# A change to a kernel

A Trainium2 kernel in raw Bass. Each change is traced through the code before it is run; then its result is given, and at the end why.

## The inputs

From the reference program:

~~~python
D_MODEL = 1024
BATCH = 1
SEQ = 1024
DEPTH = 2
DEC_BATCH = 8
DEC_SEQ = 8
PAST_LEN = 1024
PAGE_SIZE = 128
RWKV_HEAD = 64
RWKV_HEADS = D_MODEL // RWKV_HEAD
DECAY_LORA = 64
ICL_LORA = 64
GN_EPS = 64e-5
ATT_HEAD_DIM = 64
ATT_HEADS = D_MODEL // ATT_HEAD_DIM
ATT_KV_HEADS = 4
ATT_GROUP = ATT_HEADS // ATT_KV_HEADS
WINDOW = 128
BLOCK = WINDOW
ATT_SCALE = ATT_HEAD_DIM ** -0.5
NEG = -1e30
N_A = (DEPTH + 1) // 2
N_B = DEPTH // 2
ALPHA = (2 * DEPTH) ** 0.25
BETA = (8 * DEPTH) ** -0.25
LN_EPS = 1e-5
kernel_name = 'rwkv7_swa_sink_alibi_deepnorm_step'
_drawn_inputs = setup_inputs
def setup_inputs(seed: int = 0) -> dict:
    key = jax.random.key(seed)
    ks = jax.random.split(key, 26)
    f32 = jnp.float32
    D, H, N = D_MODEL, RWKV_HEADS, RWKV_HEAD
    HQ, HKV = ATT_HEADS * ATT_HEAD_DIM, ATT_KV_HEADS * ATT_HEAD_DIM
    wb = min(WINDOW, PAST_LEN)
    nrm = lambda k, shape, s: s * jax.random.normal(k, shape, f32)
    att_cols = jnp.concatenate([jnp.ones((HQ + HKV,), f32), jnp.full((HKV,), BETA, f32), jnp.ones((HQ,), f32)])
    return {
        'x_prompt': nrm(ks[0], (BATCH, SEQ, D), 1.0),
        'x_sample': nrm(ks[1], (DEC_BATCH, DEC_SEQ, D), 1.0),
        'state_wkv': nrm(ks[2], (N_A, DEC_BATCH, H, N, N), 0.3),
        'state_shift': nrm(ks[3], (N_A, DEC_BATCH, D), 1.0),
        'cache_win_k': nrm(ks[4], (N_B, DEC_BATCH, wb, ATT_KV_HEADS, ATT_HEAD_DIM), 1.0),
        'cache_win_v': nrm(ks[5], (N_B, DEC_BATCH, wb, ATT_KV_HEADS, ATT_HEAD_DIM), 1.0),
        'ln_g': 1.0 + nrm(ks[6], (DEPTH, D), 0.05),
        'ln_b': nrm(ks[7], (DEPTH, D), 0.02),
        'rwkv_mu': jax.random.uniform(ks[8], (N_A, 6, D), f32),
        'rwkv_w_in': nrm(ks[9], (N_A, 4, D, D), D ** -0.5) * jnp.array([1.0, 1.0, BETA, 1.0], f32)[None, :, None, None],
        'rwkv_w0': jax.random.uniform(ks[10], (N_A, D), f32, -6.0, 1.0),
        'rwkv_w1': nrm(ks[11], (N_A, D, DECAY_LORA), D ** -0.5),
        'rwkv_w2': nrm(ks[12], (N_A, DECAY_LORA, D), 0.5 * DECAY_LORA ** -0.5),
        'rwkv_a0': nrm(ks[13], (N_A, D), 0.3),
        'rwkv_a1': nrm(ks[14], (N_A, D, ICL_LORA), D ** -0.5),
        'rwkv_a2': nrm(ks[15], (N_A, ICL_LORA, D), 0.5 * ICL_LORA ** -0.5),
        'rwkv_k_k': 0.85 + nrm(ks[16], (N_A, D), 0.05),
        'rwkv_k_a': 1.0 + nrm(ks[17], (N_A, D), 0.05),
        'rwkv_r_k': nrm(ks[18], (N_A, H, N), 0.1),
        'rwkv_gn_g': 1.0 + nrm(ks[19], (N_A, D), 0.05),
        'rwkv_gn_b': nrm(ks[20], (N_A, D), 0.02),
        'rwkv_w_out': nrm(ks[21], (N_A, D, D), BETA * D ** -0.5),
        'att_w_in': nrm(ks[22], (N_B, D, 2 * HQ + 2 * HKV), D ** -0.5) * att_cols,
        'att_sinks': nrm(ks[23], (N_B, ATT_HEADS), 1.0),
        'att_w_out': nrm(ks[24], (N_B, HQ, D), BETA * HQ ** -0.5),
    }
def setup_inputs(seed=0):
    import zlib
    import numpy as np
    out = dict(_drawn_inputs(seed))
    spreads = {}
    factors = {'rwkv_r_k': 3.05, 'rwkv_gn_g': 6.909, 'rwkv_gn_b': 26.897, 'att_sinks': 63.059}
    for name, (base, spread) in spreads.items():
        noise = np.random.default_rng([zlib.crc32(name.encode()), seed]).standard_normal(out[name].shape)
        drawn = base * np.exp(spread * noise) if base else spread * noise
        out[name] = __import__('jax').numpy.asarray(drawn.astype(out[name].dtype))
    for name, factor in factors.items():
        out[name] = (out[name] * factor).astype(out[name].dtype)
    return out
~~~

## The kernel

This version passes the check below. Parts that the changes do not touch are left out, as marked.

~~~python
from contextlib import ExitStack
import numpy as np
import concourse.bass as bass
from concourse import mybir
F32 = mybir.dt.float32
F32R = mybir.dt.float32r
ALU = mybir.AluOpType
ACT = mybir.ActivationFunctionType
AX = mybir.AxisListType.X
D = 1024
DT = D // 128
SEQ, NB, NT = 1024, 8, 8
N = SEQ + NB * NT
TILES = SEQ // 128
H, HD = 16, 64
C = 64
KVH, G = 4, 4
WIN = 128
DECAY = -float(np.exp(-0.5))
ALPHA = 4.0 ** 0.25
SCALE = HD ** -0.5
LN_EPS, GN_EPS = 1e-5, 64e-5
PARTS = ((0, 364), (364, 364), (728, 360))
# ... lines 24 to 26 left out
class Tensors:
    def __init__(self, nc, stage, group=None):
        self.nc, self.stage, self.stack, self.sems = nc, stage, ExitStack(), []
        self.group = group
    def __enter__(self):
        return self
    def __exit__(self, *e):
        if self.group is not None:
            self.group.sems += self.sems
        elif self.sems:
            self.nc.clear_and_free_semaphores(self.sems)
            self.nc.all_engine_barrier()
        self.stack.close()
    def sb(self, name, *shape, dtype=F32):
        return self.stack.enter_context(self.nc.sbuf_tensor(f"{self.stage}_{name}", list(shape), dtype))
    def ps(self, name, *shape):
        return self.stack.enter_context(self.nc.psum_tensor(f"{self.stage}_{name}", list(shape), F32))
    def sem(self, name):
        self.sems.append(self.nc.alloc_semaphore(f"{self.stage}_{name}"))
        return self.sems[-1]
# ... lines 47 to 53 left out
def mixed_projections(nc, group, a, scr, keep, outp):
    with Tensors(nc, "mix", group) as m:
        mu, rest_mu, w0, a0 = m.sb("mu", 128, 6, DT), m.sb("rest_mu", 128, 6, DT), m.sb("w0", 128, DT), m.sb("a0", 128, DT)
        k_k, k_a, r_k = m.sb("k_k", 128, DT), m.sb("k_a", 128, DT), m.sb("r_k", 128, DT)
        headsum, headpick, ident, tiny = m.sb("headsum", 128, 128), m.sb("headpick", 128, 2), m.sb("ident", 128, 128), m.sb("tiny", 128, 1)
        lora2 = m.sb("lora2", 128, 2, 2, 128)
        wt, out = m.sb("wt", 128, 2, DT, 128), m.sb("out", 128, 2, N)
        w_high, w_low = (m.sb(x, 128, 2, DT, 128, dtype=F32R) for x in ("w_high", "w_low"))
        high, low = (m.sb(x, 128, DT, N, dtype=F32R) for x in ("high", "low"))
# ... lines 63 to 72 left out
        acc = m.ps("acc", 128, 2, 3, 512)
# ... lines 74 to 76 left out
        w_loaded, l_loaded, r_stored, g_stored, v_stored = ([m.sem(f"{x}{s}") for s in range(2)] for x in (
            "w_loaded", "l_loaded", "r_stored", "g_stored", "v_stored"))
        scaled, mixed, rounded, split, freed = (m.sem(x) for x in ("scaled", "mixed", "rounded", "split", "freed"))
        w_rounded, w_copied, w_split, acc_made, evacuated = (m.sem(x) for x in ("w_rounded", "w_copied", "w_split", "acc_made", "evacuated"))
        v_turned, v_kept, hid_acc, hid_made = (m.sem(x) for x in ("v_turned", "v_kept", "hid_acc", "hid_made"))
# ... lines 82 to 85 left out
        vec, bonused, dotted, dots_kept = (m.sem(x) for x in ("vec", "bonused", "dotted", "dots_kept"))
        r_loaded, early_stored, late_stored, reset_loaded, shift_copied = (m.sem(x) for x in (
            "r_loaded", "early_stored", "late_stored", "reset_loaded", "shift_copied"))
        V, R, K, G_ = range(4)
        JOBS = 4 * DT
# ... lines 91 to 94 left out
        VEC = 8
# ... lines 96 to 189 left out
            def _(pool):
                for j in range(DT):
                    pool.wait_ge(decayed, 3 * j + 1)
                    prompt, sample = both(decay[:, j % 2, 1])
                    pool.memset(prompt.rearrange("p (c t) -> p c t", t=C)[:, :, 0:1], 1.0).then_inc(ones_set, 1)
                    pool.memset(sample[:, :, 0:1], 1.0).then_inc(ones_set, 1)
# ... lines 196 to 576 left out
def store_tiles(eng, dram, j, row, stored):
    tiles = dram.shape[2]
    eng.dma_start(dram[0:TILES].rearrange("t p j n -> p t j n")[:, :, j, :],
                  row[:, 0:SEQ].rearrange("p (t n) -> p t n", t=TILES)).then_inc(stored, 16)
    eng.dma_start(dram[TILES, :, j, 0:NB * NT], row[:, SEQ:N]).then_inc(stored, 16)
def delta_rule(nc, group, a, scr, keep, outp, ahead):
    with Tensors(nc, "delta", group) as m:
        kr, bk = m.sb("kr", 128, 4, 2, DT, 64), m.sb("bk", 128, 2, 2, DT, 64)
        grams = m.sb("grams", 128, 3, DT, 4, 64)
        v_rows = m.sb("v_rows", 128, 3, DT, 64)
# ... lines 587 to 596 left out
        gate, gated = m.sb("gate", 128, 2, DT, 64), m.sb("gated", 128, 2, DT, 64)
# ... lines 598 to 600 left out
        block_ones, ident, unit64 = m.sb("block_ones", 128, 128), m.sb("ident", 128, 128), m.sb("unit64", 128, 64)
# ... lines 602 to 610 left out
        consts_loaded, zeroed = m.sem("consts_loaded"), m.sem("zeroed")
# ... lines 612 to 622 left out
        bonus_made, y_made, normed, y_squared, y_rooted, y_turned, y_gated = (m.sem(x) for x in (
            "bonus_made", "y_made", "normed", "y_squared", "y_rooted", "y_turned", "y_gated"))
# ... lines 625 to 628 left out
        NORM, SOLVE = 7, 15
# ... lines 630 to 1147 left out
def three_passes(pe, out, w_high, w_low, r_high, r_low, columns):
    for d in range(DT):
        for k, (w, r) in enumerate(((w_high, r_high), (w_high, r_low), (w_low, r_high))):
            mm = pe.matmul(out, w[:, d, :], r[:, d, columns], start=d == 0 and k == 0, stop=d == DT - 1 and k == 2)
    return mm
HALF = D // 2
ROW_TILES = TILES + 1
# ... lines 1155 to 1158 left out
def project_and_norm(nc, group, a, stage, weights, layer, x, parts, w, w_raw, w_raw_loaded, lines, y_tiles, x_rows, o, store, follow):
    with Tensors(nc, stage, group) as m:
        high, low = parts
        work, gain, shift, ident = lines["work"], lines["gain"], lines["shift"], lines["ident"]
        sums, less_mean, squares, root, scale = (m.sb(x, 128, ROW_TILES) for x in ("sums", "less_mean", "squares", "root", "scale"))
        eps = m.sb("eps", 128, 1)
        acc = [m.ps(f"acc{k}", 128, 512) for k in range(4)]
        turn = [m.ps(f"turn{k}", 128, 512) for k in range(4)]
# ... lines 1167 to 1169 left out
        w_high, w_low, r_high, r_low = (m.sem(x) for x in ("w_high", "w_low", "r_high", "r_low"))
        acc_made, added, summed, centred, squared, rooted, inverted, gained, normed = (m.sem(x) for x in (
            "acc_made", "added", "summed", "centred", "squared", "rooted", "inverted", "gained", "normed"))
        turned, high_kept, low_kept, stored = (m.sem(x) for x in ("turned", "high_kept", "low_kept", "stored"))
        with nc.Block() as block:
            @block.sync
            def _(sp):
# ... lines 1177 to 1181 left out
                def load_x(k):
                    half, part = k // 3, k % 3
# ... lines 1184 to 1206 left out
                if follow is not None:
                    sp.wait_ge(acc_made, ROW_TILES)
                    follow["load_first"](sp)
                    sp.wait_ge(acc_made, 2 * ROW_TILES)
                    sp.wait_ge(normed, ROW_TILES)
                    follow["sync"](sp)
                if store is not None:
                    for t in range(ROW_TILES):
                        sp.wait_ge(normed, t + 1)
                        store(sp, t, stored)
                    sp.wait_ge(stored, 16 * ROW_TILES)
# ... lines 1218 to 1223 stand in the diff
                    n = ROW_TILES * half + t
                    if half == 0:
                        pe.wait_ge(r_high, t + 1)
                    if n >= 4:
                        pe.wait_ge(added, n - 3)
                    for k, (part, weight) in enumerate(((high, 0), (low, 0), (high, 1))):
                        if half == 0 and k == 1:
                            pe.wait_ge(r_low, t + 1)
# ... lines 1232 to 1255 left out
                if follow is not None:
                    banks = (acc[2], acc[0], acc[1]), (acc[3], turn[2], turn[3])
                    def between(k):
                        if k < 2:
                            turn_rows(TILES - 1 + k)
# ... lines 1261 to 1267 stand in the diff
                    act.wait_ge(w_raw_loaded, 16 * (half + 1))
                    for d in tiles:
                        act.activation(w[half][0][:, d, :], w_raw[:, d, :], ACT.Copy).then_inc(w_high, 1)
                def round_tokens(t):
                    if y_tiles is not None:
                        act.wait_ge(y_loaded[t % 2], 16 * (t // 2 + 1))
                        n = 128 if t < TILES else NB * NT
# ... lines 1275 to 1306 left out
                act.wait_ge(r_low, ROW_TILES)
                act.wait_ge(eps_set, 1)
                for t in range(ROW_TILES):
                    sum_row(t)
                    if follow is not None and t >= 2:
                        keep_high(t - 2)
                    square_row(t)
# ... lines 1314 to 1320 stand in the diff
                    for d in tiles:
                        dve.wait_ge(w_high, DT * half + d + 1)
                        dve.tensor_tensor(w[half][1][:, d, :], w_raw[:, d, :], w[half][0][:, d, :].bitcast(F32), ALU.subtract).then_inc(w_low, 1)
                def rest_of_tokens(t):
                    dve.wait_ge(r_high, t + 1)
                    if y_tiles is not None:
                        n = 128 if t < TILES else NB * NT
# ... lines 1328 to 1369 left out
                for t in range(ROW_TILES):
                    add_rows(1, t)
                    centre_row(t)
                    if follow is not None and t >= 2:
                        keep_low(t - 2)
                    scale_row(t)
                    if follow is not None and t in (4, 6):
                        follow["split_first"](dve, t // 2 - 2)
# ... lines 1378 to 1392 stand in the diff
            sp.dma_start(wt[:, s], a["w_att"][s]).then_inc(w_loaded[s], 16)
# ... lines 1394 to 1403 stand in the diff
        dve.tensor_copy(w_high[:, s], wt[:, s]).then_inc(w_rounded, 1)
        dve.wait_ge(w_rounded, job + s + 1)
# ... lines 1406 to 1456 stand in the diff
        pv = m.ps("pv", 128, 2, 512)
        loaded = [m.sem(f"loaded{i}") for i in range(2)]
        keys_loaded = [m.sem(f"keys_loaded{i}") for i in range(2)]
        gate_loaded = [m.sem(f"gate_loaded{i}") for i in range(2)]
        v_turned, v_kept = m.sem("v_turned"), m.sem("v_kept")
# ... lines 1462 to 1468 stand in the diff
            return 128 * len(blocks(t))
        PLACE = (0, 1, 2, 3, 1, 2, 3, 1)
        with nc.Block() as block:
            @block.sync
            def _(sp):
                def load_keys(block, place, done):
                    for e in range(2):
                        for h in range(2):
                            dst = keys[64 * h:64 * h + 64, :, 128 * place:128 * place + 128].rearrange("p (i e) k -> p i e k", e=2)
                            sp.dma_start(dst[:, :, e, :], scr["ak"][block, 64 * e:64 * e + 64, :, :]).then_inc(done, 16)
                for t in range(TILES):
                    slot = t % 2
                    if t >= 2:
                        sp.wait_ge(scored, 4 * (t - 1))
                        sp.wait_ge(v_turned, t - 1)
                    sp.dma_start(q_in[:, slot], scr["aq"][t]).then_inc(loaded[slot], 16)
                    if t and PLACE[t] <= PLACE[t - 1]:
                        load_keys(t - 1, PLACE[t] - 1, keys_loaded[t % 2])
                    load_keys(t, PLACE[t], keys_loaded[t % 2])
                    sp.dma_start(v_in[:, slot], scr["av"][t]).then_inc(loaded[slot], 16)
                    if t >= 2:
# ... lines 1490 to 1511 stand in the diff
                def turn_probs(b, g):
                    pe.wait_ge(normed, 16 * b + 4 * g + 4)
                    if b or g:
                        pe.wait_ge(p_kept, 4 * b + g)
                    if g == 0:
                        pe.wait_ge(v_kept, b + 1)
                    for s in range(len(blocks(b))):
                        for h in range(4):
                            mm = pe.transpose(turn[:, s, 128 * h:128 * h + 128], score[:, b % 2, 4 * g + h, 128 * s:128 * s + 128], ident[:])
                    mm.then_inc(p_turned, 1)
# ... lines 1522 to 1530 left out
                def values(b, i):
                    pe.wait_ge(p_kept, 4 * b + 2 * i + 2)
                    if b:
                        pe.wait_ge(gated, 8 * (b - 1) + 4 * i + 4)
                    for s, k in enumerate(blocks(b)):
                        for e in range(2):
                            g = 2 * i + e
                            mm = pe.matmul(pv[64 * e:64 * e + 64, i, :], v_rows[:, k % 2, 64 * g:64 * g + 64], prob_t[:, g, s, :],
                                           start=s == 0, stop=k == b)
                    mm.then_inc(mixed, 1)
# ... lines 1541 to 1559 left out
            def _(act):
# ... lines 1561 to 1567 left out
                def raise_group(t, g):
                    act.wait_ge(lowered, 4 * t + g + 1)
                    for h in range(4 * g, 4 * g + 4):
                        act.activation(score[:, t % 2, h, 0:width(t)], score[:, t % 2, h, 0:width(t)], ACT.Exp, bias=low[:, h:h + 1],
                                       accum_out=sums[:, h:h + 1]).then_inc(raised, 1)
# ... lines 1573 to 1588 left out
            def _(dve):
# ... lines 1590 to 1622 left out
                for t in range(TILES):
                    if t >= 2:
                        dve.wait_ge(p_turned, 4 * (t - 1))
                    for g in range(KVH):
                        bias_group(t, g)
                        if g:
                            norm_group(t, g - 1)
                        if t and g % 2:
# ... lines 1631 to 1769 stand in the diff
    "gn_g": (128, DT, 64), "gn_b": (128, DT, 64), "s_sample": (128, DT, NB, 64), "w_out": (2, 128, DT, HALF),
    "ln_g": (2, 128, D), "ln_b": (2, 128, D), "x_rows": (N, D), "w_att": (20, 128, DT, 128), "w_att_out": (2, 128, DT, HALF),
    "sink": (128, H), "sink_sample": (128, 1), "k_cache": (128, NB, 2, WIN), "v_cache": (128, NB, 256),
}
_OUTS = {
    "y": (N, D), "wkv_prompt": (128, DT, 64), "wkv_sample": (128, DT, NB, 64), "shift": (NB + 1, D),
    "k_prompt": (128, 2, 128), "v_prompt": (128, 2, 128), "k_sample": (128, NB, 2, WIN), "v_sample": (WIN, NB, 256),
}
def constants():
# ... lines 1779 to 1781 left out
    before, upto = tok[:, None] < tok[None, :], tok[:, None] <= tok[None, :]
# ... lines 1783 to 1791 left out
    tables = [np.where(far < WIN, far, np.nan), np.where(own >= 0, own, np.nan)]
    bias = np.stack([np.stack([np.where(np.isnan(t), dead, -s * np.nan_to_num(t) / SCALE) for t in tables], 1)
# ... lines 1794 to 1813 left out
def program(nc, a, outp):
    scr = {}
    for name, tiles in (("g", DT), ("y", DT), ("aq", DT), ("ak", 2), ("av", 2), ("ag", DT)):
        scr[name] = nc.dram_tensor(f"scr_{name}", (TILES + 1, 128, tiles, 128), F32, kind="Internal").ap()
    for name in ("r", "xg"):
        scr[name] = nc.dram_tensor(f"scr_{name}", (DT, 128, N), F32, kind="Internal").ap()
    for name in ("kr", "bk"):
        scr[name] = nc.dram_tensor(f"scr_{name}", (TILES + 1, 128, 2, DT, 128), F32, kind="Internal").ap()
    scr["vt"] = nc.dram_tensor("scr_vt", (2 * TILES + 1, 128, DT, 64), F32, kind="Internal").ap()
    with Tensors(nc, "all") as m:
# ... lines 1824 to 1829 stand in the diff
        x, ident = m.sb("x", 128, ROW_TILES, D), m.sb("ident", 128, 128)
        tables = {"loaded": m.sem("tables_loaded"), "sink": m.sb("sink", 128, H), "ident": ident}
        def halves_of_weights(t, half):
            return tuple(t.sb(f"w{half}_{x}", 128, DT, HALF, dtype=F32R) for x in ("high", "low"))
        with Tensors(nc, "one", m) as t:
# ... lines 1835 to 1858 stand in the diff
            else:
                sp.dma_start(outp["y"][SEQ:N, :], x[128 - NB * NT:128, t, :]).then_inc(stored, 16)
        with Tensors(nc, "last", m) as t:
            high = t.sb("high", 128, DT, N, dtype=F32R)
            weights = tuple(halves_of_weights(t, half) for half in range(2))
            project_and_norm(nc, m, a, "out2", a["w_att_out"], 1, x, (high, low_of_o), weights, w_raw, w_raw_loaded, lines,
# ... lines 1865 to 1898 left out
def kernel(**inputs):
# ... lines 1900 to 1904 left out
    outp = {k: nc.dram_tensor(f"out_{k}", shape, F32, kind="ExternalOutput").ap() for k, shape in _OUTS.items()}
# ... lines 1906 to 1917 left out
~~~

## The check

Each version is built for the chip and then run in the instruction-level simulator with its race detector on. The run must end, and the outputs must be finite and agree with the reference within bounds. A version can fail by a data race, a semaphore race, a deadlock, NaN or inf, wrong values, a read of memory that it has not written, or a refusal by the build. The simulator fills memory that was never written with NaN and refuses most reads of bytes that still belong to an earlier tile.

## Change 1, to the kernel above

~~~diff
--- before.py
+++ after.py
@@ -1218,6 +1218,8 @@
             @block.gpsimd
             def _(pool):
                 pool.memset(eps[:], LN_EPS).then_inc(eps_set, 1)
+                if follow is not None:
+                    follow["pool"](pool)
             @block.tensor
             def _(pe):
                 def project(half, t):
@@ -1261,7 +1263,7 @@
                     def ready(k):
                         pe.wait_ge(added, 2 * ROW_TILES)
                         pe.wait_ge(low_kept, (6, 12, 18)[k])
-                    follow["tensor"](pe, banks, ready, between)
+                    follow["tensor"](pe, banks, turn[0:2], ready, between)
             @block.scalar
             def _(act):
                 def round_weights(half, tiles):
@@ -1314,7 +1316,7 @@
                 if follow is not None:
                     keep_high(TILES - 1)
                     keep_high(TILES)
-                    follow["scalar"](act, ((acc[2], acc[0], acc[1]), (acc[3], turn[2], turn[3])))
+                    follow["scalar"](act, ((acc[2], acc[0], acc[1]), (acc[3], turn[2], turn[3])), turn[0:2])
             @block.vector
             def _(dve):
                 def rest_of_weights(half, tiles):
@@ -1378,15 +1380,16 @@
                 if follow is not None:
                     keep_low(TILES - 1)
                     keep_low(TILES)
-                    follow["vector"](dve)
-def attention_projections(nc, group, a, scr, tables, parts, wt, weights, out):
+                    follow["vector"](dve, turn[0:2])
+def attention_projections(nc, group, a, scr, tables, parts, wt, weights, out, sample):
     m = Tensors(nc, "qkvg", group)
     r_high, r_low = parts
     w_high, w_low = weights
     w_loaded, stored = ([m.sem(f"{x}{i}") for i in range(2)] for x in ("loaded", "stored"))
     w_rounded, w_split, acc_made, evacuated, dve_turns = (m.sem(x) for x in ("w_rounded", "w_split", "acc_made", "evacuated", "dve_turns"))
-    phases = (("aq", 0, DT), ("ak", DT, 2), ("av", DT + 2, 2), ("ag", DT + 4, DT))
-    JOBS = 2 * DT + 4
+    phases = (("aq", 0, DT), ("ak", DT, 2), ("av", DT + 2, 2))
+    GATE = DT + 4
+    JOBS = GATE + DT
     group.sems += m.sems
     def load_first(sp):
         for s in range(2):
@@ -1394,10 +1397,19 @@
     def sync(sp):
         for name in ("bias", "sink"):
             sp.dma_start(tables[name][:], a[name]).then_inc(tables["loaded"], 16)
-        with sp.Fori(1, JOBS // 2) as i:
+        sample["load_caches"](sp)
+        with sp.Fori(1, GATE // 2) as i:
             for s in range(2):
                 sp.wait_ge(acc_made, 3 * (2 * i + s - 1))
                 sp.dma_start(wt[:, s], a["w_att"][2 * i + s]).then_inc(w_loaded[s], 16)
+        for n in range(GATE, JOBS):
+            sp.wait_ge(acc_made, 3 * (n - 1))
+            sp.dma_start(wt[:, n % 2], a["w_att"][n]).then_inc(w_loaded[n % 2], 16)
+            if n == GATE + 1:
+                for s in range(2):
+                    sp.wait_ge(stored[s], 32 * GATE // 2)
+                sample["load_new"](sp)
+        sample["store"](sp)
     def split(dve, i, job, s):
         dve.wait_ge(w_loaded[s], 16 * (i + 1))
         dve.sem_inc(dve_turns, 1)
@@ -1406,51 +1418,206 @@
         dve.tensor_tensor(w_low[:, s], wt[:, s], w_high[:, s].bitcast(F32), ALU.subtract).then_inc(w_split, 1)
     def split_first(dve, s):
         split(dve, 0, 0, s)
-    def vector(dve):
-        with dve.Fori(1, JOBS // 2) as i:
+    def vector(dve, spare):
+        with dve.Fori(1, GATE // 2) as i:
             for s in range(2):
                 split(dve, i, 2 * i, s)
-    def tensor(pe, banks, ready, between):
+        for n in range(GATE, JOBS):
+            split(dve, n // 2, 2 * (n // 2), n % 2)
+            sample["vector"](dve, n - GATE, spare)
+    def tensor(pe, banks, spare, ready, between):
+        def products(s, k):
+            n0, n = PARTS[k]
+            three_passes(pe, banks[s][k][:, 0:n], w_high[:, s], w_low[:, s], r_high, r_low, slice(n0, n0 + n)).then_inc(acc_made, 1)
         def body(i, job, first):
             for s in range(2):
                 pe.wait_ge(w_split, job + s + 1)
-                for k, (n0, n) in enumerate(PARTS):
+                for k in range(3):
                     if first and s == 0:
                         ready(k)
                     if not first:
                         pe.wait_ge(evacuated, 3 * (job + s - 2) + k + 1)
-                    three_passes(pe, banks[s][k][:, 0:n], w_high[:, s], w_low[:, s], r_high, r_low, slice(n0, n0 + n)).then_inc(acc_made, 1)
+                    products(s, k)
                     if first and s == 0:
                         between(k)
         body(0, 0, True)
-        with pe.Fori(1, JOBS // 2) as i:
+        with pe.Fori(1, GATE // 2) as i:
             body(i, 2 * i, False)
-    def scalar(act, banks):
+        for n in range(GATE, JOBS):
+            pe.wait_ge(w_split, n + 1)
+            for k in range(3):
+                pe.wait_ge(evacuated, 3 * (n - 2) + k + 1)
+                products(n % 2, k)
+                sample["tensor"](pe, n - GATE, k, spare)
+    def scalar(act, banks, spare):
+        def body(name, i, job, s, first):
+            if not first:
+                act.wait_ge(stored[s], 32 * i)
+            for k, (n0, n) in enumerate(PARTS):
+                act.wait_ge(acc_made, 3 * (job + s) + k + 1)
+                act.activation(out[:, s, n0:n0 + n], banks[s][k][:, 0:n], ACT.Silu if name == "ag" else ACT.Copy).then_inc(evacuated, 1)
+            act.wait_ge(evacuated, 3 * (job + s) + 3)
         for p, (name, job0, jobs) in enumerate(phases):
-            def body(i, job, first):
+            if p == 0:
                 for s in range(2):
-                    if not first:
-                        act.wait_ge(stored[s], 32 * (job0 // 2 + i))
-                    for k, (n0, n) in enumerate(PARTS):
-                        act.wait_ge(acc_made, 3 * (job + s) + k + 1)
-                        act.activation(out[:, s, n0:n0 + n], banks[s][k][:, 0:n], ACT.Silu if name == "ag" else ACT.Copy).then_inc(evacuated, 1)
-                    act.wait_ge(evacuated, 3 * (job + s) + 3)
+                    body(name, 0, 0, s, True)
+                    store_tiles(act, scr[name], s, out[:, s], stored[s])
+            with act.Fori(1 if p == 0 else 0, jobs // 2) as i:
+                for s in range(2):
+                    body(name, job0 // 2 + i, job0 + 2 * i, s, False)
                     store_tiles(act, scr[name], 2 * i + s, out[:, s], stored[s])
-            if p == 0:
-                body(0, 0, True)
-            with act.Fori(1 if p == 0 else 0, jobs // 2) as i:
-                body(i, job0 + 2 * i, False)
+        for n in range(GATE, JOBS):
+            body("ag", n // 2, 2 * (n // 2), n % 2, False)
+            store_tiles(act, scr["ag"], n - GATE, out[:, n % 2], stored[n % 2])
+            sample["scalar"](act, n - GATE, spare)
         for s in range(2):
-            act.wait_ge(stored[s], 32 * 10)
-    return {"load_first": load_first, "sync": sync, "split_first": split_first, "vector": vector, "tensor": tensor, "scalar": scalar}
-def attention(nc, group, a, scr, outp, o, tables, sample, prob_room):
+            act.wait_ge(stored[s], 32 * JOBS // 2)
+    return {"load_first": load_first, "sync": sync, "split_first": split_first, "vector": vector, "tensor": tensor, "scalar": scalar,
+            "pool": sample["pool"]}
+NEW = NB * NT
+def sample_attention(nc, group, a, scr, outp, ident, room, more_room, columns, o_sample):
+    m = Tensors(nc, "smp", group)
+    k_all, v_all, wide, bias, q_half = room
+    score, prob_t, v_rows, k_new, v_new = more_room
+    sink, top, low, sums, extra, recip = columns
+    caches_loaded, new_loaded, zeroed, widened, stored = (m.sem(x) for x in ("caches_loaded", "new_loaded", "zeroed", "widened", "stored"))
+    v_turned, v_kept, scored, biased, vec, raised, p_turned, p_kept, mixed, o_kept = (m.sem(x) for x in (
+        "v_turned", "v_kept", "scored", "biased", "vec", "raised", "p_turned", "p_kept", "mixed", "o_kept"))
+    group.sems += m.sems
+    caches = (("k_cache", k_all), ("v_cache", v_all), ("bias_sample", bias), ("sink_sample", sink))
+    NEW_LOADS = 6
+    def load_caches(sp):
+        for name, dst in caches:
+            sp.dma_start(dst[:], a[name]).then_inc(caches_loaded, 16)
+    def load_new(sp):
+        q = scr["aq"][TILES, :, :, 0:NEW]
+        for half in range(2):
+            for h in range(2):
+                dst = q_half[64 * half:64 * half + 64].rearrange("p (j h) n -> p j h n", h=2)[:, :, h, :]
+                sp.dma_start(dst, q[64 * h:64 * h + 64]).then_inc(new_loaded, 16)
+        for name, dst in (("ak", k_new), ("av", v_new)):
+            sp.dma_start(dst[:], scr[name][TILES, :, :, 0:NEW]).then_inc(new_loaded, 16)
+    def store(sp):
+        sp.wait_ge(new_loaded, 16 * NEW_LOADS)
+        sp.wait_ge(caches_loaded, 16 * len(caches))
+        for j in range(2):
+            sp.dma_start(outp["k_sample"][:, :, j, 0:WIN - NT], k_all[:, :, j, NT:WIN]).then_inc(stored, 16)
+            sp.dma_start(outp["k_sample"][:, :, j, WIN - NT:WIN], k_new[:, j, :].rearrange("p (b t) -> p b t", b=NB)).then_inc(stored, 16)
+        sp.dma_start(outp["v_sample"][0:WIN - NT], v_all[NT:WIN]).then_inc(stored, 16)
+        sp.wait_ge(v_kept, 1)
+        for b in range(NB):
+            sp.dma_start(outp["v_sample"][WIN - NT:WIN, b, :], v_rows[NT * b:NT * b + NT, :]).then_inc(stored, 16)
+        sp.wait_ge(stored, 16 * (5 + NB))
+    def pool(pool):
+        pool.wait_ge(caches_loaded, 16 * len(caches))
+        pool.memset(wide[:], 0.0).then_inc(zeroed, 1)
+        pool.wait_ge(zeroed, 1)
+        pool.wait_ge(new_loaded, 16 * NEW_LOADS)
+        for n in range(KVH):
+            p = slice(64 * (n % 2), 64 * (n % 2) + 64)
+            for b in range(NB):
+                pool.tensor_copy(wide[p, n // 2, b, 32 * n:32 * n + 32].rearrange("p (g t) -> p g t", g=G),
+                                 q_half[p, G * n:G * n + G, NT * b:NT * b + NT]).then_inc(widened, 1)
+    def tensor(pe, job, k, banks):
+        def score_sequence(b):
+            if b < 2:
+                pe.wait_ge(v_kept, 1)
+            else:
+                pe.wait_ge(biased, b - 1)
+            for j in range(2):
+                pe.matmul(banks[b % 2][:, 0:WIN], wide[:, j, b, :], k_all[:, b, j, :], start=j == 0, stop=j == 1)
+            for j in range(2):
+                mm = pe.matmul(banks[b % 2][:, WIN:WIN + NEW], wide[:, j, b, :], k_new[:, j, :], start=j == 0, stop=j == 1)
+            mm.then_inc(scored, 1)
+        def turn_probs(b):
+            if b >= 4:
+                pe.wait_ge(p_kept, b // 2 - 1)
+            at = 256 * (b % 2)
+            pe.transpose(banks[b // 2 % 2][:, at:at + 128], score[:, b, 0:WIN], ident[:])
+            mm = pe.transpose(banks[b // 2 % 2][0:NEW, at + 128:at + 256], score[:, b, WIN:WIN + NEW], ident[:])
+            if b % 2:
+                mm.then_inc(p_turned, 1)
+        def values(j):
+            pe.wait_ge(p_kept, NB // 2)
+            if j:
+                pe.wait_ge(o_kept, NB)
+            for b in range(NB):
+                o = banks[b // 4][:, 128 * (b % 4):128 * (b % 4) + 128]
+                pe.matmul(o, v_all[:, b, 128 * j:128 * j + 128], prob_t[:, b, 0, :], start=True, stop=False)
+                mm = pe.matmul(o, v_rows[0:NEW, 128 * j:128 * j + 128], prob_t[0:NEW, b, 1, :], start=False, stop=True)
+            mm.then_inc(mixed, 1)
+        if (job, k) == (2, 0):
+            pe.wait_ge(new_loaded, 16 * NEW_LOADS)
+            for j in range(2):
+                mm = pe.transpose(banks[0][0:NEW, 128 * j:128 * j + 128], v_new[:, j, :], ident[:])
+            mm.then_inc(v_turned, 1)
+            pe.wait_ge(widened, KVH * NB)
+        if job == 2 and k or job == 3 and k < 2:
+            if (job, k) == (2, 1):
+                pe.wait_ge(caches_loaded, 16 * len(caches))
+            for b in range(2):
+                score_sequence(2 * (3 * (job - 2) + k - 1) + b)
+        if job == 5 and k < 2:
+            if k == 0:
+                pe.wait_ge(vec, 5)
+            for b in range(4):
+                turn_probs(4 * k + b)
+        if job == 6 and k != 1:
+            values(k // 2)
+    def scalar(act, job, banks):
+        if job == 2:
+            act.wait_ge(v_turned, 1)
+            act.activation(v_rows[0:NEW], banks[0][0:NEW, 0:256], ACT.Copy).then_inc(v_kept, 1)
+        if job == 3:
+            act.wait_ge(vec, 2)
+            for b in range(NB):
+                act.activation(score[:, b, :], score[:, b, :], ACT.Exp, bias=low[:, b:b + 1], accum_out=sums[:, b:b + 1]).then_inc(raised, 1)
+            act.activation(extra[:], low[:], ACT.Exp, bias=sink[:]).then_inc(raised, 1)
+        if job == 5:
+            for c in range(NB // 2):
+                act.wait_ge(p_turned, c + 1)
+                bank = banks[c % 2]
+                act.activation(prob_t[:, 2 * c:2 * c + 2, 0, :], bank[:, :].rearrange("p (b s n) -> p b s n", b=2, s=2)[:, :, 0, :], ACT.Copy)
+                act.activation(prob_t[0:NEW, 2 * c:2 * c + 2, 1, :], bank[0:NEW, :].rearrange("p (b s n) -> p b s n", b=2, s=2)[:, :, 1, :], ACT.Copy).then_inc(p_kept, 1)
+    def vector(dve, job, banks):
+        if job == 3:
+            dve.wait_ge(caches_loaded, 16 * len(caches))
+            for b in range(NB):
+                dve.wait_ge(scored, b + 1)
+                dve.tensor_tensor_reduce(score[:, b, :], banks[b % 2][:, 0:WIN + NEW], bias[:, b, :], SCALE, -1e30,
+                                         ALU.add, ALU.max, top[:, b:b + 1]).then_inc(biased, 1)
+            dve.wait_ge(biased, NB)
+            dve.tensor_scalar(low[:], top[:], sink[:], None, ALU.max).then_inc(vec, 1)
+            dve.wait_ge(vec, 1)
+            dve.tensor_scalar(low[:], low[:], -1.0, None, ALU.mult).then_inc(vec, 1)
+        if job == 4:
+            dve.wait_ge(raised, NB + 1)
+            dve.tensor_tensor(sums[:], sums[:], extra[:], ALU.add).then_inc(vec, 1)
+            dve.wait_ge(vec, 3)
+            dve.reciprocal(recip[:], sums[:]).then_inc(vec, 1)
+            dve.wait_ge(vec, 4)
+            scale = recip[:, :].rearrange("p (b o) -> p b o", o=1).broadcast_to([128, NB, WIN + NEW])
+            dve.tensor_tensor(score[:], score[:], scale, ALU.mult).then_inc(vec, 1)
+        if job in (6, 7):
+            j = job - 6
+            dve.wait_ge(mixed, j + 1)
+            for c in range(2):
+                for n in (2 * j, 2 * j + 1):
+                    src = banks[c][64 * (n % 2):64 * (n % 2) + 64, :].rearrange("p (b r) -> p b r", b=4)[:, :, 32 * n:32 * n + 32]
+                    src = src.rearrange("p b (i h t) -> p i h b t", i=2, h=2)
+                    for h in range(2):
+                        dst = o_sample[64 * h:64 * h + 64, 2 * n:2 * n + 2, 32 * c:32 * c + 32].rearrange("p i (b t) -> p i b t", b=4)
+                        dve.tensor_copy(dst, src[:, :, h]).then_inc(o_kept, 1)
+    return {"load_caches": load_caches, "load_new": load_new, "store": store, "pool": pool, "tensor": tensor, "scalar": scalar, "vector": vector}
+def attention(nc, group, a, scr, outp, o, tables, o_sample, ahead):
     with Tensors(nc, "att", group) as m:
         q_in, keys = m.sb("q_in", 128, 2, DT, 128), m.sb("keys", 128, KVH, 4 * 128)
         v_in, gate = m.sb("v_in", 128, 2, 2, 128), m.sb("gate", 128, 2, DT, 128)
         v_rows = m.sb("v_rows", 128, 2, 256)
         bias, sink, ident, small_loaded = (tables[x] for x in ("bias", "sink", "ident", "loaded"))
         score = m.sb("score", 128, 2, H, 256)
-        prob_t = prob_room[:].rearrange("p (g s) n -> p g s n", s=2)
+        prob_t = m.sb("prob_t", 128, KVH, 2, 512)
+        gate_sample = m.sb("gate_sample", 128, DT, NB * NT)
         top, low, sums, extra = (m.sb(x, 128, H) for x in ("top", "low", "sums", "extra"))
         sc = m.ps("sc", 128, 2, 2, 512)
         turn = m.ps("turn", 128, 2, 512)
@@ -1462,7 +1629,8 @@
         scored, biased, topped, lowered, sunk = (m.sem(x) for x in ("scored", "biased", "topped", "lowered", "sunk"))
         raised, totalled, inverted, normed = (m.sem(x) for x in ("raised", "totalled", "inverted", "normed"))
         p_turned, p_kept, mixed, gated = (m.sem(x) for x in ("p_turned", "p_kept", "mixed", "gated"))
-        copied = m.sem("copied")
+        copied, own_loaded = m.sem("copied"), m.sem("own_loaded")
+        own_gated = m.sem("own_gated")
         def blocks(t):
             return (t,) if t == 0 else (t - 1, t)
         def width(t):
@@ -1490,22 +1658,18 @@
                         sp.wait_ge(gated, 8 * (t - 1))
                     sp.dma_start(gate[:, slot], scr["ag"][t]).then_inc(gate_loaded[slot], 16)
                     if t == 1:
-                        load_sample(sp, a, scr, sample)
+                        sp.dma_start(gate_sample[:], scr["ag"][TILES, :, :, 0:NB * NT]).then_inc(own_loaded, 16)
+                        ahead(sp)
                 sp.dma_start(outp["k_prompt"], scr["ak"][TILES - 1]).then_inc(copied, 16)
                 sp.dma_start(outp["v_prompt"], scr["av"][TILES - 1]).then_inc(copied, 16)
                 sp.wait_ge(copied, 32)
             @block.gpsimd
             def _(pool):
-                pool.memset(sample["wide"][:], 0.0).then_inc(sample["zeroed"], 1)
                 for t in range(TILES):
                     for g in range(KVH):
                         pool.wait_ge(inverted, 4 * t + g + 1)
                         for h in range(4 * g, 4 * g + 4):
                             pool.tensor_scalar(score[:, t % 2, h, 0:width(t)], score[:, t % 2, h, 0:width(t)], sums[:, h:h + 1], None, ALU.mult).then_inc(normed, 1)
-                    if t == TILES // 2:
-                        pool.wait_ge(normed, 16 * t + 16)
-                        widen_sample(pool, sample)
-                        pool.wait_ge(sample["widened"], KVH * NB)
             @block.tensor
             def _(pe):
                 pe.wait_ge(small_loaded, 32)
@@ -1631,139 +1795,11 @@
                             gate_group(t - 1, g - 1)
                             gate_group(t - 1, g)
                     norm_group(t, KVH - 1)
+                    if t == 1:
+                        dve.wait_ge(own_loaded, 16)
+                        dve.tensor_tensor(o[:, :, SEQ:N], o_sample[:], gate_sample[:], ALU.mult).then_inc(own_gated, 1)
                 for g in range(KVH):
                     gate_group(TILES - 1, g)
-NEW = NB * NT
-def sample_buffers(m):
-    t = {
-        "q_half": m.sb("q_half", 128, H, NEW),
-        "wide": m.sb("wide", 128, 2, NB, 128),
-        "k_all": m.sb("k_all", 128, NB, 2, WIN), "k_new": m.sb("k_new", 128, 2, NEW), "v_new": m.sb("v_new", 128, 2, NEW),
-        "v_all": m.sb("v_all", 128, NB, 256), "gate": m.sb("gate", 128, DT, NEW), "bias": m.sb("bias", 128, NB, WIN + NEW),
-        "sink": m.sb("sink", 128, 1),
-    }
-    return {**t, **{name: m.sem(f"sample_{name}") for name in ("loaded", "zeroed", "widened")}}
-SAMPLE_LOADS = 11
-def load_sample(sp, a, scr, t):
-    q = scr["aq"][TILES, :, :, 0:NEW]
-    for half in range(2):
-        for h in range(2):
-            dst = t["q_half"][64 * half:64 * half + 64].rearrange("p (j h) n -> p j h n", h=2)[:, :, h, :]
-            sp.dma_start(dst, q[64 * h:64 * h + 64]).then_inc(t["loaded"], 16)
-    for name, src in (("k_new", scr["ak"][TILES, :, :, 0:NEW]), ("v_new", scr["av"][TILES, :, :, 0:NEW]),
-                      ("gate", scr["ag"][TILES, :, :, 0:NEW]), ("k_all", a["k_cache"]), ("v_all", a["v_cache"]),
-                      ("bias", a["bias_sample"]), ("sink", a["sink_sample"])):
-        sp.dma_start(t[name][:], src).then_inc(t["loaded"], 16)
-def widen_sample(pool, t):
-    pool.wait_ge(t["zeroed"], 1)
-    pool.wait_ge(t["loaded"], 16 * SAMPLE_LOADS)
-    for n in range(KVH):
-        p = slice(64 * (n % 2), 64 * (n % 2) + 64)
-        for b in range(NB):
-            pool.tensor_copy(t["wide"][p, n // 2, b, 32 * n:32 * n + 32].rearrange("p (g t) -> p g t", g=G),
-                             t["q_half"][p, G * n:G * n + G, NT * b:NT * b + NT]).then_inc(t["widened"], 1)
-def sample_attention(nc, group, a, scr, outp, o, tables, t, ahead):
-    wide, k_all, k_new, v_new, v_all, gate, bias, sink, loaded, widened = (t[x] for x in (
-        "wide", "k_all", "k_new", "v_new", "v_all", "gate", "bias", "sink", "loaded", "widened"))
-    with Tensors(nc, "smp", group) as m:
-        v_rows = m.sb("v_rows", NEW, 256)
-        score = m.sb("score", 128, NB, WIN + NEW)
-        prob_t = m.sb("prob_t", 128, 2, 2, 128)
-        ident, ident_loaded = tables["ident"], tables["loaded"]
-        top, low, sums, extra, recip = (m.sb(x, 128, NB) for x in ("top", "low", "sums", "extra", "recip"))
-        sc, turn = m.ps("sc", 128, 2, 512), m.ps("turn", 128, 2, 512)
-        pv = m.ps("pv", 128, 4, 512)
-        v_turned, v_kept = m.sem("v_turned"), m.sem("v_kept")
-        scored, biased, vec, raised, p_turned, p_kept, mixed, gated = (m.sem(x) for x in (
-            "scored", "biased", "vec", "raised", "p_turned", "p_kept", "mixed", "gated"))
-        stored = m.sem("stored")
-        with nc.Block() as block:
-            @block.sync
-            def _(sp):
-                ahead(sp)
-                sp.wait_ge(loaded, 16 * SAMPLE_LOADS)
-                for j in range(2):
-                    sp.dma_start(outp["k_sample"][:, :, j, 0:WIN - NT], k_all[:, :, j, NT:WIN]).then_inc(stored, 16)
-                    sp.dma_start(outp["k_sample"][:, :, j, WIN - NT:WIN], k_new[:, j, :].rearrange("p (b t) -> p b t", b=NB)).then_inc(stored, 16)
-                sp.dma_start(outp["v_sample"][0:WIN - NT], v_all[NT:WIN]).then_inc(stored, 16)
-                sp.wait_ge(v_kept, 1)
-                for b in range(NB):
-                    sp.dma_start(outp["v_sample"][WIN - NT:WIN, b, :], v_rows[NT * b:NT * b + NT, :]).then_inc(stored, 16)
-                sp.wait_ge(stored, 16 * (5 + NB))
-            @block.tensor
-            def _(pe):
-                pe.wait_ge(loaded, 16 * SAMPLE_LOADS)
-                pe.wait_ge(ident_loaded, 32)
-                for j in range(2):
-                    mm = pe.transpose(turn[0:NEW, 0, 128 * j:128 * j + 128], v_new[:, j, :], ident[:])
-                mm.then_inc(v_turned, 1)
-                pe.wait_ge(widened, KVH * NB)
-                for b in range(NB):
-                    if b >= 2:
-                        pe.wait_ge(biased, b - 1)
-                    for j in range(2):
-                        pe.matmul(sc[:, b % 2, 0:WIN], wide[:, j, b, :], k_all[:, b, j, :], start=j == 0, stop=j == 1)
-                    for j in range(2):
-                        mm = pe.matmul(sc[:, b % 2, WIN:WIN + NEW], wide[:, j, b, :], k_new[:, j, :], start=j == 0, stop=j == 1)
-                    mm.then_inc(scored, 1)
-                pe.wait_ge(v_kept, 1)
-                pe.wait_ge(vec, 5)
-                def turn_probs(b):
-                    if b >= 2:
-                        pe.wait_ge(p_kept, b - 1)
-                    pe.transpose(turn[:, b % 2, 0:128], score[:, b, 0:WIN], ident[:])
-                    pe.transpose(turn[0:NEW, b % 2, 128:256], score[:, b, WIN:WIN + NEW], ident[:]).then_inc(p_turned, 1)
-                turn_probs(0)
-                for b in range(NB):
-                    if b + 1 < NB:
-                        turn_probs(b + 1)
-                    pe.wait_ge(p_kept, b + 1)
-                    for j in range(2):
-                        out = pv[:, 2 * j + b // 4, 128 * (b % 4):128 * (b % 4) + 128]
-                        pe.matmul(out, v_all[:, b, 128 * j:128 * j + 128], prob_t[:, b % 2, 0, :], start=True, stop=False)
-                        mm = pe.matmul(out, v_rows[:, 128 * j:128 * j + 128], prob_t[0:NEW, b % 2, 1, :], start=False, stop=True)
-                    mm.then_inc(mixed, 1)
-            @block.scalar
-            def _(act):
-                act.wait_ge(v_turned, 1)
-                act.activation(v_rows[:], turn[0:NEW, 0, 0:256], ACT.Copy).then_inc(v_kept, 1)
-                act.wait_ge(vec, 2)
-                for b in range(NB):
-                    act.activation(score[:, b, :], score[:, b, :], ACT.Exp, bias=low[:, b:b + 1], accum_out=sums[:, b:b + 1]).then_inc(raised, 1)
-                act.activation(extra[:], low[:], ACT.Exp, bias=sink[:]).then_inc(raised, 1)
-                for b in range(NB):
-                    act.wait_ge(p_turned, b + 1)
-                    if b >= 2:
-                        act.wait_ge(mixed, b - 1)
-                    act.activation(prob_t[:, b % 2, 0, :], turn[:, b % 2, 0:128], ACT.Copy)
-                    act.activation(prob_t[0:NEW, b % 2, 1, :], turn[0:NEW, b % 2, 128:256], ACT.Copy).then_inc(p_kept, 1)
-            @block.vector
-            def _(dve):
-                dve.wait_ge(loaded, 16 * SAMPLE_LOADS)
-                for b in range(NB):
-                    dve.wait_ge(scored, b + 1)
-                    dve.tensor_tensor_reduce(score[:, b, :], sc[:, b % 2, 0:WIN + NEW], bias[:, b, :], SCALE, -1e30,
-                                             ALU.add, ALU.max, top[:, b:b + 1]).then_inc(biased, 1)
-                dve.wait_ge(biased, NB)
-                dve.tensor_scalar(low[:], top[:], sink[:], None, ALU.max).then_inc(vec, 1)
-                dve.wait_ge(vec, 1)
-                dve.tensor_scalar(low[:], low[:], -1.0, None, ALU.mult).then_inc(vec, 1)
-                dve.wait_ge(raised, NB + 1)
-                dve.tensor_tensor(sums[:], sums[:], extra[:], ALU.add).then_inc(vec, 1)
-                dve.wait_ge(vec, 3)
-                dve.reciprocal(recip[:], sums[:]).then_inc(vec, 1)
-                dve.wait_ge(vec, 4)
-                scale = recip[:, :].rearrange("p (b o) -> p b o", o=1).broadcast_to([128, NB, WIN + NEW])
-                dve.tensor_tensor(score[:], score[:], scale, ALU.mult).then_inc(vec, 1)
-                dve.wait_ge(mixed, NB)
-                for n in range(KVH):
-                    for h in range(2):
-                        src = pv[64 * (n % 2):64 * (n % 2) + 64, 2 * (n // 2):2 * (n // 2) + 2, :]
-                        src = src.rearrange("p c (b r) -> p (c b) r", b=4)[:, :, 32 * n:32 * n + 32].rearrange("p b (i h t) -> p i h b t", i=2, h=2)[:, :, h]
-                        for i in range(2):
-                            p = slice(64 * h, 64 * h + 64)
-                            dve.tensor_tensor(o[p, 2 * n + i, SEQ:N].rearrange("p (b t) -> p b t", b=NB), src[:, i],
-                                              gate[p, 2 * n + i, :].rearrange("p (b t) -> p b t", b=NB), ALU.mult).then_inc(gated, 1)
 _INS = {
     "xpad": (128, DT, XPAD), "mu": (128, 6, DT), "w0": (128, DT), "a0": (128, DT), "lora1": (128, 2, DT, 64),
     "lora2": (DT, 64, 2, 128), "w_in": (4, DT, 128, DT, 128), "k_k": (128, DT), "k_a": (128, DT), "r_k": (128, DT),
@@ -1824,6 +1860,9 @@
         keep = {"bonus": m.sb("bonus", 128, 2 * TILES + 1, DT), "ends": m.sb("ends", 128, DT, SEQ // C),
                 "ends_sample": m.sb("ends_sample", 128, DT, NB)}
         mixed_projections(nc, None, a, scr, keep, outp)
+        with Tensors(nc, "sample_rows", m) as t:
+            more_room = (t.sb("score", 128, NB, WIN + NEW), t.sb("prob_t", 128, NB, 2, 128), t.sb("v_rows", 128, 256),
+                         t.sb("k_new", 128, 2, NEW), t.sb("v_new", 128, 2, NEW))
         w_raw, w_raw_loaded = m.sb("w_raw", 128, DT, HALF), m.sem("w_raw_loaded")
         w_out_loaded = m.sem("w_out_loaded")
         delta_rule(nc, None, a, scr, keep, outp, lambda sp: sp.dma_start(w_raw[:], a["w_out"][0]).then_inc(w_out_loaded, 16))
@@ -1835,24 +1874,26 @@
             second = halves_of_weights(t, 1)
         with Tensors(nc, "two", m) as t:
             low_of_o = t.sb("low", 128, DT, N, dtype=F32R)
-        o = m.sb("o", 128, DT, N)
+        with Tensors(nc, "sample", m) as t:
+            room = (t.sb("k_all", 128, NB, 2, WIN), t.sb("v_all", 128, NB, 256), t.sb("wide", 128, 2, NB, 128),
+                    t.sb("bias", 128, NB, WIN + NEW), t.sb("q_half", 128, H, NEW))
+        o, o_sample = m.sb("o", 128, DT, N), m.sb("o_sample", 128, DT, NEW)
         with Tensors(nc, "norm", m) as t:
             lines = {"work": t.sb("work", 128, 2, D), "gain": t.sb("gain", 128, D), "shift": t.sb("shift", 128, D), "ident": ident}
         tables["bias"] = m.sb("bias", 128, H, 2, 128)
+        columns = m.sb("sample_sink", 128, 1), *(m.sb(f"sample_{x}", 128, NB) for x in ("top", "low", "sums", "extra", "recip"))
+        sample = sample_attention(nc, m, a, scr, outp, ident, room, more_room, columns, o_sample)
         with Tensors(nc, "one_first", m) as t:
             first = halves_of_weights(t, 0)
         with Tensors(nc, "qkvg_room", m) as t:
             wt, out = t.sb("wt", 128, 2, DT, 128), t.sb("out", 128, 2, N)
             weights = tuple(t.sb(f"w_{x}", 128, 2, DT, 128, dtype=F32R) for x in ("high", "low"))
             parts = tuple(t.sb(f"r_{x}", 128, DT, N, dtype=F32R) for x in ("high", "low"))
-            follow = attention_projections(nc, m, a, scr, tables, parts, wt, weights, out)
+            follow = attention_projections(nc, m, a, scr, tables, parts, wt, weights, out, sample)
             project_and_norm(nc, m, a, "out1", a["w_out"], 0, x, parts, (first, second), w_raw, w_out_loaded, lines,
                              scr["y"], a["x_rows"], None, None, follow)
-        with Tensors(nc, "sample", m) as t:
-            sample = sample_buffers(t)
-            attention(nc, m, a, scr, outp, o, tables, sample, w_raw)
-            sample_attention(nc, m, a, scr, outp, o, tables, sample,
-                             lambda sp: sp.dma_start(w_raw[:], a["w_att_out"][0]).then_inc(w_raw_loaded, 16))
+        attention(nc, m, a, scr, outp, o, tables, o_sample,
+                  lambda sp: sp.dma_start(w_raw[:], a["w_att_out"][0]).then_inc(w_raw_loaded, 16))
         def store_rows(sp, t, stored):
             if t < TILES:
                 sp.dma_start(outp["y"][128 * t:128 * t + 128, :], x[:, t, :]).then_inc(stored, 16)
~~~

### Trace

Step 1, the hunks in order.
- `project_and_norm`: Pool also runs `follow["pool"]`; the tensor, scalar and vector followers receive `turn[0:2]`, two PSUM banks.
- `attention_projections`: phases aq, ak, av keep `Fori` loops. GATE = DT + 4 = 12 and JOBS = 20, so jobs 12..19 are unrolled and call `sample[...]` after parts of each job.
- `sample_attention`: no block of its own now. It returns pieces for each engine, using `banks[0..1]`, buffers `room`, `more_room`, `columns` and semaphores `smp_*`.
- `attention`: own `prob_t` and `gate_sample`; `ahead` at t = 1; a multiply of `o_sample` into `o[:, :, SEQ:N]`; the Pool sample work is gone.
- `program`: "sample_rows" is opened and closed before `w_raw`, "sample" before `o`; `o_sample` and `columns` are new.

Step 2, aliasing. `more_room` is score 6144 + prob_t 8192 + v_rows 1024 + k_new 512 + v_new 512 = 16384 bytes, the size of `w_raw` (8·512·4), allocated after it is freed. `room` is 8192·3 + 6144 + 4096 = 34816, the size of `o` (8·1088·4). It also covers `second`, 32768 bytes. Can the caches land on weights still being read? `load_caches` runs inside `follow["sync"]`, behind `sp.wait_ge(acc_made, 2 * ROW_TILES)`, so all projections with `second` are done. `wide` is zeroed only after `pool.wait_ge(caches_loaded, 16 * len(caches))`, which inherits that order. `o` itself is written in `attention`, later. These overlaps are ordered.

Step 3, space at the peak (out1 phase). keep 1312, w_raw 16384, x 36864, ident 512, sink 64, o 34816, o_sample 2048, bias 16384, columns 164, qkvg_room 33280 + 69632 = 102912, sums and eps 184. The total is 211644 bytes against about 208 KiB. Rounding the small tensors to 32 bytes adds about 200. It fits by roughly 1.1 KiB on the printed lines; lines 1167 to 1169 are left out, so any tensor there is unknown. PSUM stays at eight banks in both stages.

Step 4, the new loads. At n = 13, SP waits `acc_made` 36, loads `wt[:, 1]`, then waits `stored[s]` for 32·12//2 = 192. Jobs 0..11 give six stores of 32 per slot, so 192 is the full count. The Scalar queue starts job 12's store only after its own wait of `stored[0]` for 32·6 = 192, so no later increment can satisfy the wait early. `load_new` then reads `scr["aq"]`, `["ak"]` and `["av"]` after every write has landed. `new_loaded` reaches 4·16 + 2·16 = 96 = 16·6, as awaited.

Step 5, Tensor queue for jobs 12 and 13 (sample job 0 and 1). Each k waits `evacuated` for 3(n−2)+k+1, runs `products`, and the sample call matches no branch. After job 13, `acc_made` is 3·14 = 42.

Step 6, Tensor queue for job n = 14 (sample job 2), by hand.
- k = 0: `products(0, 0)` brings `acc_made` to 43. Branch `(job, k) == (2, 0)`: wait `new_loaded` 96, two transposes of `v_new` into `banks[0]`, `v_turned` = 1, then wait `widened` 32, which Pool supplies.
- k = 1: `products(0, 1)` brings `acc_made` to 44. Branch `job == 2 and k`: wait `caches_loaded` 64, then `score_sequence(2 * (3 * 0 + 1 - 1) + 0)` = `score_sequence(0)`. With b < 2 it executes `pe.wait_ge(v_kept, 1)`.
- k = 2: `products(0, 2)`, which would bring `acc_made` to 45, stands behind that wait on the same queue.

Step 7, who raises `v_kept`? Only `act.activation(v_rows[0:NEW], ...).then_inc(v_kept, 1)` in the sample's `scalar`, under `job == 2`. The Scalar loop is `body("ag", n // 2, 2 * (n // 2), n % 2, False)`, then `store_tiles`, then `sample["scalar"](act, n - GATE, spare)`. For n = 14, `body("ag", 7, 14, 0, False)` waits `stored[0]` 224, then `acc_made` 3·14 + k + 1 = 43, 44, 45 for k = 0, 1, 2, and finally `evacuated` 45. The sample call comes after all three.

Step 8, can the Scalar queue get past 45? `acc_made` is raised only by `products`, once per call, three per job; at this point it is 44. The 45th increment belongs to `products(0, 2)` of job 14, behind the Tensor wait on `v_kept`. The Trainium skill describes ScalarE as strict FIFO, and on TensorE lets only weight loads move ahead of matmuls while the matmuls stay in program order. So neither queue can skip ahead. Tensor holds `v_kept` ≥ 1 at acc_made 44, Scalar holds `acc_made` ≥ 45. That is a closed cycle, and no timing alters it.

Step 9, whether the other engines could break it. DVE at n = 15 can split, because SP needs `acc_made` 42, and then waits `scored` 1, which Tensor never gives. SP at n = 16 waits `acc_made` 45. Pool is finished. All remain stuck.

Step 10, the remaining places.
- The same shape recurs in job 5: `turn_probs(4)` at k = 1 waits `p_kept` 1, while Scalar's `body` for n = 17 needs `acc_made` 54 from k = 2.
- Scores 2..7 wait `biased` from DVE at n = 15; that queue needs only its split first, so this wait alone would close.
- `values(1)` at job 6, k = 2 waits `o_kept` 8; DVE issues 2·2·2 = 8 copies at job 6 after `mixed` 1. That count agrees.
- In `attention`, the multiply of `o_sample` follows the earlier block, and the `w_raw` prefetch at t = 1 follows the awaited sample stores.

Step 11, weighing. No earlier race, uninitialised read or illegal operand shows up in the printed lines; the tight space is the only earlier risk, and it sums below the limit. The certain fault on every schedule is the cycle in job 14 between `v_kept` and `acc_made`. The forecast is that the run hangs there.

Verdict before the run: it deadlocks (chance of passing: 3 in 100).

### Result

The version deadlocked.

~~~text
DeadlockException: Deadlock detected!
simulate(): machine quiescent with 53 timeline(s) still parked — deadlock:
  core 0 I-13999: parked on SemWait { wait: SyncWait { sync_type: semaphore, id: 124, ant_name: Some("qkvg_acc_made"), wait_mode: sem_ge_imm, wait_value: Some(45), wait_reg: None }, receive_overhead_ns: 0 }
  core 0 I-15202: parked on SemWait { wait: SyncWait { sync_type: semaphore, id: 109, ant_name: Some("smp_v_kept"), wait_mode: sem_ge_imm, wait_value: Some(1), wait_reg: None }, receive_overhead_ns: 29 }
  core 0 I-16015: parked on SemWait { wait: SyncWait { sync_type: semaphore, id: 124, ant_name: Some("qkvg_acc_made"), wait_mode: sem_ge_imm, wait_value: Some(45), wait_reg: None }, receive_overhead_ns: 8 }
[cut]
~~~

## Trying a fix

Steps 6 to 8 found it: I-15202 is parked on `smp_v_kept` 1, while two waits need `qkvg_acc_made` 45. The `v_new` turn and its copy must move one job earlier. Step 10's second cycle, `p_kept` against `acc_made` 54, needs `turn_probs(4)` to `turn_probs(7)` moved to job 6.

~~~diff
--- before.py
+++ after.py
@@ -1547,5 +1547,5 @@
                 mm = pe.matmul(o, v_rows[0:NEW, 128 * j:128 * j + 128], prob_t[0:NEW, b, 1, :], start=False, stop=True)
             mm.then_inc(mixed, 1)
-        if (job, k) == (2, 0):
+        if (job, k) == (1, 2):
             pe.wait_ge(new_loaded, 16 * NEW_LOADS)
             for j in range(2):
@@ -1558,13 +1558,13 @@
             for b in range(2):
                 score_sequence(2 * (3 * (job - 2) + k - 1) + b)
-        if job == 5 and k < 2:
-            if k == 0:
+        if (job, k) in ((5, 0), (6, 0)):
+            if job == 5:
                 pe.wait_ge(vec, 5)
             for b in range(4):
-                turn_probs(4 * k + b)
+                turn_probs(4 * (job - 5) + b)
         if job == 6 and k != 1:
             values(k // 2)
     def scalar(act, job, banks):
-        if job == 2:
+        if job == 1:
             act.wait_ge(v_turned, 1)
             act.activation(v_rows[0:NEW], banks[0][0:NEW, 0:256], ACT.Copy).then_inc(v_kept, 1)
~~~

Scalar now needs only `acc_made` 42 before `v_kept`, and 54 before the probability copies; Tensor reaches both without awaiting those copies. `new_loaded` at job 13 depends on stores of jobs 0 to 11 only. At job 18 `turn_probs` precedes `values(0)`, whose `p_kept` 4 comes from Scalar's job 17 call. Buffers and totals stay equal. The main risk is a race or wrong value in change 1 that the deadlock hid. Chance of passing: 82 in 100.

The patched version passed the check.

The run confirms that both moves together end and give agreeing outputs; the patched version was not run on a chip. The patch cures the fault. No run tested the job 6 move alone. It gives up the later place of the `new_loaded` and `widened` waits: Tensor now waits for both in job 13. The forecast's "needs only `acc_made` 42" is too narrow: Scalar also waits `v_turned` 1. The words "must move one job earlier" and "needs" are too strict: by the code, waits for `v_kept` and `p_kept` placed after the `k` = 2 products of their own job would also let Scalar reach its count (not run).

## Why change 1 failed

The rule is that each queue runs in order: the PSUM page of the Trainium skill calls ScalarE strict FIFO and keeps matmuls in program order. In the older kernel the sample had its own block, so no projection counter stood in Scalar's way. The debugging page lists unsatisfiable waits as a cause of hangs, so a chip would hang too (not run).

The trace in hindsight. The forecast of the deadlock was right, and Steps 6 to 8 decided it. Their values recount, and the message prints both waits.

Step 3 leans on unseen lines: its total excludes the left-out ones. Step 2's placement of `second` is printed, since `second = halves_of_weights(t, 1)` stands in the diff under "one", which closes before "sample" opens. Step 2 quotes no ordering line for `more_room` over `w_raw`. That the program was built and run settles the space doubt.

Step 10 named a second cycle at job 5, which the first run could not reach. The patched version lacks it: the last four turns moved to job 6, so Scalar's job 5 call can meet them while Tensor is in job 18.

To carry over. When one engine's work is interleaved between the products of another loop, check each new wait placed mid-job. If its producer runs only after a wait for an increment that stands behind the new wait on the same queue, the two queues block each other. Here that increment was the job's last product.
